# A change to a kernel

A Trainium2 kernel in raw Bass. Each change is traced through the code before it is run; then its result is given, and at the end why.

## The inputs

From the reference program:

~~~python
D_MODEL = 2048
BATCH = 1
SEQ = 256
DEPTH = 2
GDN_HEADS = 16
GDN_HEAD_DIM = 128
GDN_WIDTH = GDN_HEADS * GDN_HEAD_DIM
GDN_CHUNK = 64
CONV_K = 4
CONV_CH = 3 * GDN_WIDTH
SWA_Q_HEADS = 32
SWA_KV_HEADS = 4
SWA_HEAD_DIM = 64
SWA_GROUP = SWA_Q_HEADS // SWA_KV_HEADS
SWA_WIDTH = SWA_Q_HEADS * SWA_HEAD_DIM
SWA_KV_WIDTH = SWA_KV_HEADS * SWA_HEAD_DIM
WINDOW = 128
SWA_BLOCK = 128
ROPE_THETA = 10000.0
NORM_EPS = 1e-6
L2_EPS = 1e-6
SPLIT_SIZES = (CONV_CH, GDN_HEADS, GDN_HEADS, GDN_WIDTH,
               SWA_WIDTH, SWA_KV_WIDTH, SWA_KV_WIDTH, SWA_WIDTH,
               D_MODEL, D_MODEL)
IN_COLS = CONV_CH + 2 * GDN_HEADS + GDN_WIDTH + 2 * SWA_WIDTH + 2 * SWA_KV_WIDTH + 2 * D_MODEL
DEPTH_2 = 1
GRID_W = 64
D_ATTN = D_MODEL // 2
HEAD_DIM = 128
N_ATTN_HEADS = D_ATTN // HEAD_DIM
WIN_R = 8
WIN_C = 16
D_REC = D_MODEL - D_ATTN
REC_BLOCKS = 8
REC_BLOCK_W = D_REC // REC_BLOCKS
CONV_W = 4
C_RG = 8.0
D_IN_PROJ = 3 * D_ATTN + 2 * D_REC
D_PLE = 256
def setup_inputs(seed=0):
    out = dict(first_inputs(seed))
    for name, value in second_inputs(seed + 1).items():
        if name != "x":
            out[name + "_2"] = value
    return out
def setup_inputs(seed=0):
    import zlib
    import numpy as np
    out = dict(_drawn_inputs(seed))
    spreads = {}
    factors = {'norm_w': 3.577,
     'gdn_norm_w': 4.21,
     'swa_sinks': 8.0,
     'g_mix_pre_2': 2.748,
     'rpb_2': 8.0,
     'b_rg_a_2': 60.222,
     'b_rg_i_2': 30.931,
     'g_attn_out_2': 17.029,
     'g_rec_out_2': 16.956,
     'g_mix_post_2': 3.901,
     'g_ffn_pre_2': 3.738,
     'g_ffn_post_2': 18.267,
     'g_ple_pre_2': 32.152,
     'g_ple_post_2': 25.147,
     'conv_b_2': 4.267}
    for name, (base, spread) in spreads.items():
        noise = np.random.default_rng([zlib.crc32(name.encode()), seed]).standard_normal(out[name].shape)
        drawn = base * np.exp(spread * noise) if base else spread * noise
        out[name] = __import__('jax').numpy.asarray(drawn.astype(out[name].dtype))
    for name, factor in factors.items():
        out[name] = (out[name] * factor).astype(out[name].dtype)
    return out
~~~

## The kernel

This version passes the check below. Parts that the changes do not touch are left out, as marked.

~~~python
import itertools
from contextlib import ExitStack
import numpy as np
import concourse.bass as bass
from concourse import mybir
F32 = mybir.dt.float32
F32R = mybir.dt.float32r
I32 = mybir.dt.int32
ALU = mybir.AluOpType
ACT = mybir.ActivationFunctionType
AX = mybir.AxisListType
P = 128
# ... lines 13 to 17 left out
PAIRS = HEADS // 2
KV = 4
# ... lines 20 to 25 left out
Q_PRE, Q_GDN, Q_END, Q_SWA, Q_OUT = 1, 2 * PAIRS, 8, 2 * KV, 4
Q_LAYER = Q_PRE + Q_GDN + Q_END + Q_SWA + Q_END + Q_OUT
END_A, END_B = Q_PRE + Q_GDN, Q_PRE + Q_GDN + Q_END + Q_SWA
Q_NA, Q_RG, Q_MIX, Q_FF, Q_PLE = 6, 4, 4, 3 * FF_GROUPS, 4
Q_SECOND = LAYERS * Q_LAYER
N_Q = Q_SECOND + Q_NA + Q_RG + Q_MIX + Q_FF + Q_PLE
CONST_AT, CONST_N = {}, 0
for _name, _n in (("ident", 128), ("ones", 128), ("swap", 128), ("m_low", 128), ("m_up", 128),
# ... lines 34 to 49 left out
class Steps:
# ... lines 51 to 56 left out
    def sem(self, who):
        if who not in self.sems:
            self.sems[who] = self.ctx.enter_context(self.nc.semaphore(f"{self.stage}_{who}_done"))
        return self.sems[who]
# ... lines 61 to 64 left out
    def done(self, inst, who, step):
# ... lines 66 to 72 left out
        inst.then_inc(self.sem(who), 16 if who == "dma" else 1)
    def wait_runs(self, eng, who, runs):
        assert who in self.seeded, (self.stage, who)
        eng.wait_ge(self.sem(who), runs * len(self.places.get(who, [])) + 1)
    def seed(self, eng, who):
        if who in self.seeded:
            eng.sem_inc(self.sem(who), 1)
    def wait(self, eng, who, step, run=0):
        known = self.places.get(who, [])
        at = known.index(step) + 1 if step in known else 1
        unit = 16 if who == "dma" else 1
        eng.wait_ge(self.sem(who), (run * len(known) + at) * unit + (1 if who in self.seeded else 0))
def build_program(nc, places, x_t, c_t, pos, stream, ada, ple_w, ple_x, rg_w, rpb, consts, params, params2, out_t, until=None):
    ctx = ExitStack()
    with ctx:
        def sb(name, shape, dt=F32):
            return ctx.enter_context(nc.sbuf_tensor(name, shape, dt))
        def sem(name):
            return ctx.enter_context(nc.semaphore(name))
# ... lines 92 to 103 left out
        KR = sb("KR", [P, KV, T])
        VB = sb("VB", [P, 2, KV * 64])
# ... lines 106 to 114 left out
        B = PB[2:8]
        gm_more = sb("gm_more", [P, D])
        rows_d = nc.dram_tensor("rows_d", [2, HEADS, T], F32).ap()
        def const(name, a=0, b=None):
            at, n = CONST_AT[name]
            return C[:, at + a:at + (n if b is None else b)]
        def par(l, name, a=0, n=None):
            at, m = PAR_AT[name]
            return PAR[:, l, bass.ds(at + a, m if n is None else n)]
        def sec(name, a=0, n=None):
            at, m = SEC_AT[name]
            return SEC[:, bass.ds(at + a, m if n is None else n)]
        def ws(at, *shape, of=WS):
            n = int(np.prod(shape))
            v = of[:, at:at + n]
            if len(shape) == 2:
                v = v.rearrange("p (a b) -> p a b", b=shape[1])
            if len(shape) == 3:
                v = v.rearrange("p (a b c) -> p a b c", b=shape[1], c=shape[2])
            return v
        ident, ones = const("ident"), const("ones")
        Yf = Y[:].rearrange("p a b -> p (a b)")
        landed = [sem(f"raw{i}_landed") for i in range(4)]
        raw_used = sem("raw_used")
        hi_ready = sem("hi_ready")
        lo_ready = sem("lo_ready")
        half_used = sem("half_used")
        tile_ready = sem("tile_ready")
        tile_taken = sem("tile_taken")
        const_in = sem("const_in")
        mod_ready = sem("mod_ready")
        x_in = sem("x_in")
        out_done = sem("out_done")
        stages = []
        def stage(name, seeded=()):
            stages.append(Steps(nc, ctx, name, places, seeded))
            return stages[-1]
        def seed(eng, who):
            for S in stages:
                S.seed(eng, who)
        st_ada = stage("ada")
        st_apply, st_fin = stage("mod_norm"), stage("fin")
        st_n = [stage(f"norm{n}") for n in range(4)]
        st_p = [stage(f"post{n}") for n in range(3)]
        st_gm = stage("gate_sum")
        gm_in = [sem(f"gate_slab{i}_in") for i in range(3)]
        gm_used = sem("gate_slabs_used")
        st_setup = stage("setup")
        TILES = 180
        few_raw = ws(6656, KT, 2 * HEADS)
        st_pre = stage("pre")
        st_gdn = stage("gdn", seeded=("dve",))
        st_fr = stage("gdn_front")
# ... lines 168 to 174 stand in the diff
        ada_in = [sem(f"ada{i}_in") for i in range(4)]
        ada_used = sem("ada_used")
        zz_clear = sem("zz_clear")
        next_in = [sem(f"next_slab{i}_in") for i in range(5)]
        next_used = sem("next_slabs_used")
        st_stat, st_mod, st_next = stage("stat"), stage("mod"), stage("next_ada")
        ada_ring = [raw[:, n, :] for n in range(4)]
        ada_acc = [gm_more[:], ws(2 * D, D)]
        sq_of = ws(0, KT, T)
        cin = ws(0, 6, T + 3, of=Yf)
        cs = ws(1554, 6, T, of=Yf)
        zin = ws(3090, 2, T, of=Yf)
        Sst = ws(3602, 2, P, of=Yf)
        gb = ws(0, 2, 2, T)
        E = ws(1024, 3, 512)
        tok3 = ws(2560, 3, 512)
        Mm = ws(4096, 4, P)
        Mt = ws(4608, 4, P)
        Zz = ws(5120, 4, P)
        U = ws(5632, 4, P)
        WT = ws(6144, 2, P)
        Zq = ws(6400, T)
        n_of, t_of, tt_of, n_pair = ws(5632, P), ws(5760, P), ws(5888, P), ws(6016, P)
        of_unit = SEC_X[:, 4:8]
        zs = ws(6656, 2, T)
        ot, osq, tv = ws(2560, 2, T), ws(3072, 2, T), ws(3584, 2, T)
        cs2, tm2 = ws(0, 4, T, of=gm_more), ws(1024, 4, T, of=gm_more)
        def pe_half(pe, q, sbk, k, fill, bank, xh, xl, between=None, tiles=None, each=None):
            out = G[bank]
            pe.wait_ge(lo_ready, q * 8 + (2 * sbk + k + 1))
            if k == 0:
                pe.wait_ge(tile_taken, fill + 1)
            s = (2 * sbk + k) % 4
            for j in range(KT // 2):
                if j == KT // 4 and between:
                    between()
                kt = k * (KT // 2) + j
                if tiles and kt % 4 == 0:
                    tiles(kt // 4)
                if each:
                    each(kt)
                wh, wl = Wh[:, s, j * P:(j + 1) * P], Wl[:, s, j * P:(j + 1) * P]
                first, last = kt == 0, kt == KT - 1
                pe.matmul(out[:, 0:T], wh, xh[:, kt, :], start=first, stop=False)
                pe.matmul(out[:, 0:T], wh, xl[:, kt, :], start=False, stop=False)
                mm = pe.matmul(out[:, 0:T], wl, xh[:, kt, :], start=False, stop=last)
            mm.then_inc(half_used, 1)
        def pe_wide(pe, q, sbk, k, fill, bank, x, tiles=None):
            out = G[bank]
            pe.wait_ge(lo_ready, q * 8 + (2 * sbk + k + 1))
            if k == 0:
                pe.wait_ge(tile_taken, fill + 1)
            s = (2 * sbk + k) % 4
# ... lines 228 to 264 left out
        def dve_tile(dve, q, sbk, fill, bank, dst):
            dve.wait_ge(half_used, q * 8 + (2 * sbk + 2))
            dve.wait_ge(tile_taken, fill + 2)
            return dve.tensor_reduce(dst, G[bank][:, :].rearrange("p (x t) -> p t x", x=2), AX.X, ALU.add).then_inc(tile_taken, 1)
# ... lines 269 to 272 left out
            act.copy(Wh[:, n % 4, :], raw[:, (sbk + 2) % 4, k * (D // 2):(k + 1) * (D // 2)]).then_inc(hi_ready, 1)
        def dve_low(dve, q, sbk, k):
            n = 2 * sbk + 4 + k
            dve.wait_ge(hi_ready, q * 8 + n + 1)
            dve.tensor_tensor(Wl[:, n % 4, :], raw[:, (sbk + 2) % 4, k * (D // 2):(k + 1) * (D // 2)],
                              Wh[:, n % 4, :].bitcast(F32), ALU.subtract).then_inc(lo_ready, 1)
        def act_tile(act, q, sbk):
            act.wait_ge(half_used, q * 8 + (2 * sbk + 2))
        block = ctx.enter_context(nc.Block())
        @block.sync
        def _(sp):
            sp.dma_start(C[:], consts).then_inc(const_in, 16)
            sp.dma_start(PAR[:], params).then_inc(const_in, 16)
            sp.dma_start(SEC[:], params2).then_inc(const_in, 16)
            sp.dma_start(CA[:], c_t).then_inc(const_in, 16)
            sp.dma_start(Y[:, 0:1, :].bitcast(I32), pos).then_inc(const_in, 16)
            for n in range(4):
                sp.dma_start(ada_ring[n], ada[0, n * P:(n + 1) * P, 0:D]).then_inc(ada_in[n], 16)
            sp.dma_start(X[:], x_t).then_inc(x_in, 16)
            for n in range(4, 2 * KT):
                sp.wait_ge(ada_used, n - 3)
                sp.dma_start(ada_ring[n % 4], ada[0, n % KT * P:(n % KT + 1) * P, n // KT * D:(n // KT + 1) * D]).then_inc(ada_in[n % 4], 16)
            def front_block(l, s):
                first = l * (4 * Q_LAYER + 4)
                if s < 2:
                    sp.dma_start(raw[:, s, :], stream[first + 4 + s]).then_inc(landed[s], 16)
                else:
                    k2 = stream[first + 2 * s - 4:first + 2 * s - 2].rearrange("b p (k c) -> p k b c", c=P)
                    for b in range(2):
                        i = sp.dma_start(raw[:, s, :].rearrange("p (k b c) -> p k b c", b=2, c=64)[:, :, b, :], k2[:, :, b, 0:64])
                        i.then_inc(key_in[s - 2] if b == 0 else landed[s], 16)
            def few_slab(l):
                for x in range(2):
                    w = stream[l * (4 * Q_LAYER + 4) + 6 + x].rearrange("p (k c) -> p k c", c=P)
                    sp.dma_start(few_raw[:, :, x * HEADS:(x + 1) * HEADS], w[:, :, 0:HEADS]).then_inc(few_in, 16)
            few_slab(0)
            for s in range(4):
                sp.wait_ge(ada_used, 2 * KT - 3 + s)
                front_block(0, s)
            def quad(q, blocks, step=1):
                for s in range(4):
                    sp.wait_ge(lo_ready, q * 8 + (2 * s - 6))
                    sp.dma_start(raw[:, s, :], stream[blocks + step * s]).then_inc(landed[s], 16)
            def quads(first, last, past):
                with sp.Fori(first, last) as q:
                    quad(q, q * 4 + past)
            for l in range(LAYERS):
                q0, past = l * Q_LAYER, 4 * l + 4
                with sp.Fori(0, PAIRS) as i:
                    q, at = i * 2 + (q0 + Q_PRE), i * 8 + (4 * q0 + 4 * Q_PRE + past)
                    quad(q, at + 2)
                    for s in range(4):
                        sp.wait_ge(lo_ready, q * 8 + (8 + 2 * s - 6))
                        sp.dma_start(raw[:, s, :], stream[at + (6 + s) % 8]).then_inc(landed[s], 16)
# ... lines 327 to 333 stand in the diff
                        front_block(1, s)
                    sp.wait_ge(next_used, 4 * KT)
                    few_slab(1)
            quads(Q_SECOND, N_Q, 4 * LAYERS)
            for g in range(4):
                st_p[2].wait(sp, "dve", f"x{g}")
                sp.dma_start(out_t[:, 4 * g:4 * g + 4, :], X[:, 4 * g:4 * g + 4, :]).then_inc(out_done, 16)
            sp.wait_ge(out_done, 64)
        out_sq = [ws(1024, 4, T), ws(2048, 4, T)]
        LN_EXP, ROOTS = 6, 3
        def act_table(act, held):
            act.add_instruction(mybir.InstLoadActFuncSet(act_func_set_id=held, name=nc.get_next_instruction_name(), engine=mybir.EngineType.Activation, ins=[], outs=[]))
        def act_stat(act, run, first=False):
            S = st_stat
            if first:
                S.start("act")
                for g in range(4):
                    n = 3 if g == 3 else 4
                    S.done(act.activation(sq_of[:, 4 * g:4 * g + n, :], X[:, 4 * g:4 * g + n, :], ACT.Square), "act", f"sq{g}")
                S.done(act.activation(sq_of[:, KT - 1, :], X[:, KT - 1, :], ACT.Square), "act", "sq_last")
            act_table(act, LN_EXP)
            S.wait(act, "pe", "sum", run)
            S.done(act.activation(RS[:, 0, :], B[0][:, 0:T], ACT.Ln, bias=const("eps"), scale=1.0 / D), "act", "ln")
            S.wait(act, "act", "ln", run)
            S.done(act.activation(RS[:, 0, :], RS[:, 0, :], ACT.Exp, scale=-0.5, bias=const("zero")), "act", "rstd")
        def pe_stat(pe, run, g, sq):
            S = st_stat
            if g == 0:
                S.start("pe")
            S.wait(pe, "act", f"sq{g}", run)
            for j in range(4):
                if g == j == 3:
                    S.wait(pe, "act", "sq_last", run)
                i = pe.matmul(B[0][:, 0:T], ones, sq[:, j, :], start=g == 0 and j == 0, stop=g == 3 and j == 3)
            S.done(i, "pe", "sum" if g == 3 else f"sum{g}")
        def act_mod_norm(act, l):
            S = st_apply
            S.start("act")
            act.wait_ge(mod_ready, l * 2 + 1)
            for j in range(KT):
                S.wait(act, "dve", f"a{j}", l)
                S.done(act.activation(Hh[:, j, :], Y[:, j, :], ACT.Identity, bias=MOD[:, j:j + 1]), "act", f"hi{j}")
        def dve_mod_norm(dve, l):
            S = st_apply
            S.start("dve")
            st_stat.wait(dve, "act", "rstd", l)
            dve.wait_ge(mod_ready, l * 2 + 1)
            def low(j):
                S.wait(dve, "act", f"hi{j}", l)
                S.done(dve.scalar_tensor_tensor(Hl[:, j, :], Y[:, j, :], MOD[:, j:j + 1], Hh[:, j, :].bitcast(F32), ALU.add, ALU.subtract), "dve", f"lo{j}")
            for j in range(KT):
                S.done(dve.scalar_tensor_tensor(Y[:, j, :], X[:, j, :], NW[:, j:j + 1], RS[:, 0, :], ALU.mult, ALU.mult), "dve", f"a{j}")
                if j > 1:
                    low(j - 2)
# ... lines 388 to 411 left out
        def act_rstd(act, S, src, to, count, name, wait=None):
# ... lines 413 to 415 left out
            S.done(act.activation(RS[:, to, :], src, ACT.Ln, bias=const("eps"), scale=1.0 / count), "act", f"ln_{name}")
            S.wait(act, "act", f"ln_{name}")
            S.done(act.activation(RS[:, to, :], RS[:, to, :], ACT.Exp, scale=-0.5, bias=const("zero")), "act", name)
# ... lines 419 to 674 left out
        def pe_pre(pe, l):
            S, q, f = st_pre, l * Q_LAYER, l * TILES
# ... lines 677 to 703 left out
        def pe_keys(pe, l):
            S = st_pre
            pe.wait_ge(tile_taken, l * TILES + (4 + 2))
            S.done(pe.matmul(B[0][:, :], const("swap"), kx, start=True, stop=True), "pe", "swap")
        def act_pre(act, l):
            S, q, f = st_pre, l * Q_LAYER, l * TILES
# ... lines 710 to 747 left out
        def dve_pre(dve, l):
            S, q = st_pre, l * Q_LAYER
# ... lines 750 to 773 left out
        def dve_keys(dve, l):
            S = st_pre
            dve.wait_ge(tile_taken, l * TILES + (4 + 2))
            S.done(dve.tensor_tensor(kc, kx, ROPE[:, 0:1, :].to_broadcast([P, 2, T]), ALU.mult), "dve", "k_cos")
            S.wait(dve, "pe", "swap", l)
            S.done(dve.tensor_tensor(ks, B[0][:, :].rearrange("p (a b) -> p a b", b=T), ROPE[:, 1:2, :].to_broadcast([P, 2, T]), ALU.mult), "dve", "k_sin")
            S.wait(dve, "dve", "k_sin", l)
            for h in range(2):
                half = slice(64 * h, 64 * h + 64)
                for to in range(2):
                    S.done(dve.tensor_tensor(KR[64 * to:64 * to + 64, h::2, :], kc[half], ks[half], ALU.add), "dve", f"k_rot{h}{to}")
# ... lines 785 to 790 left out
        def tok(a, c, half=None):
            if half is not None:
                return TOK[:, a, :].rearrange("p (c h t) -> p c h t", h=2, t=2)[:, bass.ds(c, 1), :, half].rearrange("p c h -> p (c h)").unsqueeze(2).to_broadcast([P, 2, P])
# ... lines 794 to 810 left out
        def pe_gdn(pe, l, i, fresh, chain):
            S, F, q = st_gdn, st_fr, l * Q_LAYER + Q_PRE + 2 * i
# ... lines 813 to 827 left out
            def out_first():
# ... lines 829 to 834 left out
                S.done(m, "pe", "KV")
# ... lines 836 to 842 left out
            def before(n):
# ... lines 844 to 854 left out
                if LEVEL <= n < LEVEL + PACKED:
# ... lines 856 to 860 left out
                    S.done(pe.transpose(B[1][:, 0:P], t_of, ident), "pe", f"turn{s}")
# ... lines 862 to 916 left out
            for n in range(16):
# ... lines 918 to 920 left out
                pe_half(pe, q + b // 4, b % 4, k, l * TILES + 4 + i * 8 + b, b % 2, Hh, Hl, between=lambda: between(n))
        def act_gdn(act, l, i, fresh, chain):
            S, F, q = st_gdn, st_fr, l * Q_LAYER + Q_PRE + 2 * i
# ... lines 924 to 930 left out
            def work(n):
                if n == 0:
                    S.done(act.activation(zs, zin, ACT.Tanh, scale=0.5), "act", "tanh_z")
                    S.done(act.activation(gb[:, 0], gb[:, 0], ACT.Exp), "act", "exp_gc")
                if n == 1:
                    S.wait(act, "dve", "N1", r)
                    for i in range(4):
                        at = slice(32 * i, 32 * i + 32)
                        S.done(act.copy(n_of[at].rearrange("p (u c) -> p u c", u=4), u4(E[at, 1, :])[:, :, at]), "act", f"n_of{i}")
                if LEVEL <= n < LEVEL + PACKED:
                    s = 2 << (n - LEVEL)
                    S.wait(act, "pe", f"turn{s}", r)
                    S.done(act.copy(tt_of, B[1][:, 0:P]), "act", f"tt_of{s}")
                if n == LEVEL + 2:
                    for i in range(2):
                        at = slice(64 * i, 64 * i + 64)
                        S.done(act.copy(n_pair[at].rearrange("p (u c) -> p u c", u=4), u4(E[at, 1, :])[:, :, 64 * i + 32:64 * i + 64]), "act", f"n_pair{i}")
                if n == LEVEL + PACKED:
                    S.wait(act, "pe", "turn64", r)
                    S.done(act.copy(Mt[:], u4(B[2][:, :])), "act", "Mt")
                if n == SCAN:
                    S.wait(act, "pe", "U", r)
                    S.done(act.copy(U[:], u4(B[0][:, :])), "act", "U")
                if n == SCAN + 3:
                    S.wait(act, "pe", "o_second", r)
                    S.done(act.activation(osq, B[5][:, :].rearrange("p (a b) -> p a b", b=T), ACT.Square), "act", "osq")
                    S.done(act.copy(ot, B[5][:, :].rearrange("p (a b) -> p a b", b=T)), "act", "ot")
                if n == SCAN + 4:
                    act_table(act, LN_EXP)
                    S.wait(act, "pe", "ossq", r)
                    S.done(act.activation(osq, B[4][:, :].rearrange("p (a b) -> p a b", b=T), ACT.Ln, scale=1.0 / P, bias=const("eps")), "act", "o_ln")
                    S.wait(act, "act", "o_ln", r)
                    S.done(act.activation(osq, osq, ACT.Exp, scale=-0.5, bias=const("zero")), "act", "o_rs")
                if n == SCAN + 6:
                    S.wait(act, "dve", "o_out", r)
                    S.done(act.copy(Oh[:, bass.ds(c * 2, 2), :], ot), "act", "o_hi")
# ... lines 967 to 992 left out
            for n in range(16):
                if chain:
                    work(n)
# ... lines 996 to 999 left out
                if k and fresh:
# ... lines 1001 to 1003 left out
                    dst = cin[:, b, 3:3 + T] if b < 6 else zin[:, b - 6, :]
                    act.copy(dst, G[b % 2][:, 0:T]).then_inc(tile_taken, 1)
# ... lines 1006 to 1010 left out
            if fresh:
                act.wait_ge(tile_taken, l * TILES + 4 + i * 8 + 8 + 2)
# ... lines 1013 to 1044 left out
        def dve_gdn(dve, l, i, fresh, chain):
            S, F, q = st_gdn, st_fr, l * Q_LAYER + Q_PRE + 2 * i
# ... lines 1047 to 1053 left out
            def conv(m, taps):
                dst = cs2[:, m, :] if m < 4 else cs[:, m, :]
                dve.wait_ge(tile_taken, l * TILES + 4 + i * 8 + (m + 1) + 2)
                for t in taps:
                    w = par(l, "conv", i * 24 + m * 4 + t, 1)
                    if t == 0:
                        x = dve.tensor_scalar(dst, cin[:, m, 0:T], w, None, ALU.mult)
                    else:
                        F.wait(dve, "dve", f"conv{m}_{t - 1}", f)
                        x = dve.scalar_tensor_tensor(dst, cin[:, m, t:t + T], w, dst, ALU.mult, ALU.add)
# ... lines 1064 to 1086 left out
            def after(n):
# ... lines 1088 to 1097 left out
                if n == 1:
                    for m in range(2):
                        S.wait(dve, "pe", "k_tok", r)
                        half = slice(1 - m, 4, 2)
                        S.done(dve.tensor_tensor(u4(tok3[:, m, :])[:, half, :], u4(B[2][:, :])[:, half, :], tok((2, 4)[m], c, 1 - m), ALU.mult), "dve", f"kt{m}")
# ... lines 1103 to 1126 left out
                if n == SCAN:
                    S.wait(dve, "pe", "KV", r)
# ... lines 1129 to 1177 left out
        def end_at(l, half):
            return (l * Q_LAYER + (END_A, END_B)[half] + 2, l * TILES + (68, 132)[half] + 8)
        def pe_end(pe, l, half, tail=None):
            q, f = end_at(l, half)
            def ready(kt):
                if half == 0 and kt == KT - 2:
                    st_gdn.wait(pe, "dve", "o_lo", l * PAIRS + PAIRS - 1)
                if half and kt in (4, 10):
                    tail(16 if kt == 4 else 17)
                if half and kt >= KT - 4:
                    st_swa.wait(pe, "dve", f"lo{kt - KT + 4}", l * KV + KV - 1)
# ... lines 1189 to 1192 left out
            def gated(q, f, last=False):
                for b in range(4):
                    if last and half == 0 and b == 3:
# ... lines 1196 to 1198 left out
            with pe.Fori(0, 3) as j:
                gated(j + (q + 2), j * 4 + (f + 8))
            gated(q + 5, f + 20, last=True)
        def act_end(act, l, half):
            q, f = end_at(l, half)
            slabs = (act_gate_slabs, act_next_slabs)[half]
            if half == 0:
                st_gdn.wait(act, "dve", "o_lo", l * PAIRS + PAIRS - 1)
            else:
                st_swa.wait(act, "dve", "lo3", l * KV + KV - 1)
                st_y.start("act")
            slabs(act, l, -1)
            for b in range(24):
                if half and b == 23:
# ... lines 1213 to 1215 left out
                if half and b == 23:
# ... lines 1217 to 1231 left out
        def dve_end(dve, l, half):
            S = st_end[half]
            S.start("dve")
            q, f = end_at(l, half)
            slabs = (dve_gate_slabs, dve_next_slabs)[half]
            if half:
                st_y.start("dve")
            for b in range(24):
                late = b == 0 or half and b == 23
                if half and b == 23:
                    dve_y(dve, l, 0)
                dve_low(dve, q + b // 4, b % 4, 0)
                if half and b == 23:
# ... lines 1245 to 1247 left out
                if b < 8 or b % 2:
# ... lines 1249 to 1252 left out
                    if half == 0:
# ... lines 1254 to 1260 left out
                if half and b == 23:
# ... lines 1262 to 1266 left out
        qx, zx, qr, zsb = ws(0, 4, T), ws(1024, 4, T), ws(2048, 4, T), ws(3072, 4, T)
        Pm = [ws(4096, 2, 384), ws(4864, 2, 384)]
        qs = ws(0, 4, T, of=gm_more)
# ... lines 1270 to 1274 left out
        def pe_swa(pe, l, g, chain):
            S, q = st_swa, l * Q_LAYER + Q_PRE + Q_GDN + Q_END + 2 * g
            if chain:
                S.start("pe")
                c = g - 1
                r = l * KV + c
            def before(n):
                if n % 4 == 1 and n < 16:
                    t = n // 4
                    if t == 0:
                        st_rot.wait(pe, "act", "kg", r)
                        st_rot.wait(pe, "dve", "turned0", r)
                    else:
                        S.wait(pe, "dve", f"win{t - 1}", r)
                    if t == 2:
                        st_rot.wait(pe, "dve", "turned1", r)
# ... lines 1291 to 1298 left out
                    halves = [slice(64 * h, 64 * h + 64) for h in range(2)]
                    for h in range(2):
                        pe.matmul(B[4][halves[h], 0:P], vg[:, 0, :], PT[:, h, 0:P], start=True, stop=True)
                    for h in range(2):
                        pe.matmul(B[4][halves[h], P:2 * P], vg[:, 0, :], PT[:, h, P:2 * P], start=True, stop=False)
                    for h in range(2):
                        m = pe.matmul(B[4][halves[h], P:2 * P], vg[:, 1, :], PT[:, h, 2 * P:3 * P], start=False, stop=True)
                    S.done(m, "pe", f"pv{t}")
                if n % 4 == 0 and n:
                    t = n // 4 - 1
                    S.wait(pe, "dve", f"prob{t}", r)
                    for h in range(2):
                        for x in range(3):
                            m = pe.transpose(B[2 + h][:, x * P:(x + 1) * P], Pm[t % 2][:, h, x * P:(x + 1) * P], ident)
                    S.done(m, "pe", f"turn{t}")
            f0 = l * TILES + 100 + g * 8
            if not chain:
                pe_half(pe, q, 0, 0, f0, 0, Hh, Hl)
            for n in range(1, 16):
                if chain:
                    before(n)
                b, k = n // 2, n % 2
                pe_half(pe, q + b // 4, b % 4, k, f0 + b, b % 2, Hh, Hl)
            if isinstance(g, int) and g == KV:
                return before
            if chain:
                before(16)
            pe_half(pe, q + 2, 0, 0, f0 + 8, 0, Hh, Hl, between=(lambda: before(17)) if chain else None)
        def act_swa(act, l, g, chain):
            S, q = st_swa, l * Q_LAYER + Q_PRE + Q_GDN + Q_END + 2 * g
            if chain:
                S.start("act")
                c = g - 1
                r = l * KV + c
            def work(n):
                t = n // 4
                if n == 0:
                    S.done(act.activation(zsb, zx, ACT.Tanh, scale=0.5), "act", "tanh_z")
                    S.done(act.copy(vg, VB[:, :, bass.ds(c * 64, 64)]), "act", "vg")
                if n % 4 == 2 and n > 2:
                    S.wait(act, "dve", f"o{t - 1}", r)
                    S.done(act.copy(Oh[:, bass.ds(c * 4 + t - 1, 1), :].rearrange("p a b -> p (a b)"), of), "act", f"hi{t - 1}")
                if n % 4 == 2 and n < 16:
                    S.wait(act, "dve", f"negm{t}", r)
                    for h in range(2):
                        for x, (a, b) in enumerate(((0, 128), (128, 384))):
                            m = 2 * h + x
                            S.done(act.activation(Pm[t % 2][:, h, a:b], Pm[t % 2][:, h, a:b], ACT.Exp, scale=0.125,
                                                  bias=negm[:, m:m + 1], accum_out=den[:, m:m + 1]), "act", f"exp{t}_{m}")
                    S.done(act.activation(esink, esink, ACT.Exp), "act", f"esink{t}")
                if n % 4 == 0 and n:
                    t = n // 4 - 1
                    S.wait(act, "pe", f"turn{t}", r)
# ... lines 1352 to 1373 stand in the diff
                    if isinstance(g, int) and g == KV:
                        act.activation(gates8[:, b, :], G[b % 2][:, 0:T], ACT.Tanh, scale=0.5).then_inc(tile_taken, 1)
# ... lines 1376 to 1394 stand in the diff
                st_rot.done(act.copy(kg, KR[:, bass.ds(g, 1), :].rearrange("p a b -> p (a b)")), "act", "kg")
            if chain:
                work(18)
        def dve_swa(dve, l, g, chain):
            S, q = st_swa, l * Q_LAYER + Q_PRE + Q_GDN + Q_END + 2 * g
            if chain:
                S.start("dve")
                c = g - 1
                r = l * KV + c
            def before(n):
                t = n // 4
                if n == 0:
                    st_rot.wait(dve, "dve", "turned0", r)
                    S.wait(dve, "act", "vg", r)
                    S.done(dve.scalar_tensor_tensor(zsb, zsb, 1.0, zx, ALU.add, ALU.mult), "dve", "rot")
                if n % 4 == 1:
                    S.wait(dve, "pe", f"score{t}", r)
                    for h in range(2):
                        S.done(dve.tensor_tensor(Pm[t % 2][:, h, :], B[h][:, 0:384], const("win"), ALU.add), "dve", f"w{t}" if h == 0 else f"win{t}")
                    S.wait(dve, "dve", f"win{t}", r)
                    S.done(dve.tensor_reduce(mx[:, 0::2], Pm[t % 2][:, :, 0:128], AX.X, ALU.max), "dve", f"mxa{t}")
                    S.done(dve.tensor_reduce(mx[:, 1::2], Pm[t % 2][:, :, 128:384], AX.X, ALU.max), "dve", f"mxb{t}")
                    sink = par(l, "sinks", c * 8 + 2 * t, 2).unsqueeze(2).to_broadcast([P, 2, 2])
                    m4 = mx.rearrange("p (h x) -> p h x", x=2)
                    S.wait(dve, "dve", f"mxb{t}", r)
                    S.done(dve.scalar_tensor_tensor(m4, m4, 0.125, sink, ALU.mult, ALU.max), "dve", f"m{t}")
                    S.wait(dve, "dve", f"m{t}", r)
                    S.done(dve.tensor_tensor(esink.rearrange("p (h x) -> p h x", x=2), sink, m4, ALU.subtract), "dve", f"sm{t}")
                    S.done(dve.tensor_scalar(negm, mx, -1.0, None, ALU.mult), "dve", f"negm{t}")
                if n % 4 == 3:
                    S.wait(dve, "act", f"esink{t}", r)
                    S.done(dve.tensor_tensor(den, den, esink, ALU.add), "dve", f"den{t}")
                    S.wait(dve, "dve", f"den{t}", r)
                    S.done(dve.tensor_scalar(den, den, 2.0, None, ALU.mult), "dve", f"den2{t}")
                    S.wait(dve, "dve", f"den2{t}", r)
                    S.done(dve.reciprocal(den, den), "dve", f"rden{t}")
                    S.wait(dve, "dve", f"rden{t}", r)
                    for m in range(4):
                        a, b = ((0, 128), (128, 384))[m % 2]
                        x = dve.tensor_scalar(Pm[t % 2][:, m // 2, a:b], Pm[t % 2][:, m // 2, a:b], den[:, m:m + 1], None, ALU.mult)
                        S.done(x, "dve", f"prob{t}" if m == 3 else f"p{t}_{m}")
                if n % 4 == 2 and n > 2:
                    t -= 1
                    S.wait(dve, "pe", f"pv{t}", r)
                    if t:
                        S.wait(dve, "act", f"hi{t - 1}", r)
                        S.wait(dve, "dve", f"lo{t - 1}", r)
                    S.done(dve.tensor_tensor(of, B[4][:, 0:T], zsb[:, t, :], ALU.mult), "dve", f"o{t}")
            def after(n):
                if n % 4 == 2 and n > 2:
                    t = n // 4 - 1
                    S.wait(dve, "act", f"hi{t}", r)
                    at = bass.ds(c * 4 + t, 1)
# ... lines 1448 to 1454 stand in the diff
                R.done(dve.tensor_tensor(qr[:, two, :], qr[:, two, :], qs[:, two, :], ALU.add), "dve", f"turned{x}")
            for n in range(16):
                if chain:
                    before(n)
                if n or not chain:
                    late = 1 if chain else 0
# ... lines 1461 to 1469 stand in the diff
                dve_low(dve, q + 1, 3, 1)
                before(18)
                after(18)
        fin_sq, fin_acc = ws(1024, 4, 2, T), ws(3072, 2, T)
        def act_out(act, l):
            (st_fin if l else st_stat).start("act")
            q0 = END_B + Q_END
            def squares(j, a, b, name):
                act.wait_ge(tile_taken, l * TILES + 164 + 4 * j + b + 2)
                if j < 2 and l == 0:
                    st_next.wait(act, "pe", "sums0")
                elif j >= 2:
                    st_stat.wait(act, "pe", f"sum{j - 2}", l + 1)
                st_stat.done(act.activation(out_sq[j % 2][:, a:b, :], X[:, 4 * j + a:4 * j + b, :], ACT.Square), "act", name)
            def both(t):
                S = st_fin
                act.wait_ge(tile_taken, l * TILES + 164 + t + 3)
                if t > 3:
                    S.wait(act, "dve", f"acc{max(t - 4, 1)}")
                S.done(act.activation(fin_sq[:, t % 4, 0, :], X[:, t, :], ACT.Square), "act", f"sq{t}")
                S.done(act.activation(fin_sq[:, t % 4, 1, :], X[:, t, :], ACT.Square, scale=sec("final", t, 1)), "act", f"sqw{t}")
            for t in range(4 * Q_OUT):
                j, b = t // 4, t % 4
                act_cast(act, l * Q_LAYER + q0 + j, b, 0)
                act_next_slabs(act, l, 24 + t)
                act_cast(act, l * Q_LAYER + q0 + j, b, 1)
                if l:
                    if t:
                        both(t - 1)
                elif j and b == 1:
                    squares(j - 1, 0, 4, f"sq{j - 1}")
            if l:
                both(4 * Q_OUT - 1)
            else:
                squares(Q_OUT - 1, 0, 3, f"sq{Q_OUT - 1}")
                squares(Q_OUT - 1, 3, 4, "sq_last")
        def dve_out(dve, l):
            q0 = END_B + Q_END
            S = st_fin
            def both(t):
                S.wait(dve, "act", f"sqw{t}")
                if t == 1:
                    i = dve.tensor_tensor(fin_acc, fin_sq[:, 0], fin_sq[:, 1], ALU.add)
                else:
                    S.wait(dve, "dve", f"acc{t - 1}")
                    i = dve.tensor_tensor(fin_acc, fin_acc, fin_sq[:, t % 4], ALU.add)
                S.done(i, "dve", f"acc{t}")
            if l:
                S.start("dve")
                S.done(dve.tensor_tensor(NW[:], sec("final"), sec("mix_pre"), ALU.mult), "dve", "w")
                S.done(dve.memset(TOK[:, 0, 0:1], EPS2), "dve", "eps2")
            for t in range(4 * Q_OUT):
                q, f, b = l * Q_LAYER + q0 + t // 4, l * TILES + 164 + t, t % 4
# ... lines 1523 to 1539 left out
        def pe_out(pe, l):
            q0 = END_B + Q_END
            for j in range(Q_OUT):
                for b in range(4):
                    if j + b == 0:
                        pe_pair(pe, l * Q_LAYER + q0, l * TILES + 164, H, False,
                                lambda kt: st_y.wait(pe, "dve", f"lo{kt // 4}", l) if kt % 4 == 0 else None)
                    for k in range(2 if j or b > 1 else 0):
                        pe_half(pe, l * Q_LAYER + (q0 + j), b, k, l * TILES + (164 + j * 4 + b), b % 2, Hh, Hl)
# ... lines 1549 to 1592 left out
        Q2, F2 = Q_SECOND, LAYERS * TILES
        HN = D // 2 // P
        def pe_na(pe):
            S = st_na
            S.start("pe")
            for h in range(HN + 1):
# ... lines 1599 to 1606 left out
                for n in range(6):
# ... lines 1608 to 1617 left out
                    if h and n == 3:
# ... lines 1619 to 1622 left out
                        S.done(m, "pe", f"turn{h - 1}")
# ... lines 1624 to 1630 left out
        def act_na(act):
            S = st_na
            S.start("act")
            for h in range(HN + 1):
                x = (h - 1) % 2
                for n in range(6):
# ... lines 1637 to 1649 left out
                    if h and n == 4:
                        S.wait(act, "pe", f"turn{h - 1}")
# ... lines 1652 to 1686 left out
        def dve_na(dve):
            S = st_na
            S.start("dve")
            for h in range(HN + 1):
                for n in range(6):
                    if h and n == 0:
                        S.wait(dve, "pool", f"bias{h - 1}")
                        S.wait(dve, "pe", f"score{h - 1}")
                        if h > 1:
                            S.wait(dve, "pe", f"turn{h - 2}")
# ... lines 1697 to 1754 left out
        dead = CONST_AT["swap"][0]
# ... lines 1756 to 1769 left out
        def act_ple_load(act):
            S = st_ple
            S.start("act")
            for n, (dst, a, b) in enumerate(((gm_more[:].rearrange("p (a b) -> p a b", b=T), 0, 8), (low_ple, 8, 11), (ROPE[:], 11, 13), (vbt, 13, 15), (ple_last.unsqueeze(1), 15, 16))):
                S.done(act.dma_start(dst, ple_w[:, a:b, :]), "dma", f"ple_w{n}")
# ... lines 1775 to 1838 left out
        def act_rg(act, i, gemm, chain):
# ... lines 1840 to 1843 left out
            for b in range(4):
# ... lines 1845 to 1874 left out
                if chain and b == 1:
                    for m in range(2):
                        S.wait(act, "pe", f"gates{m}", r)
                        for x, dst in enumerate((ga_t, gi_t)):
                            for z in range(2):
                                S.done(act.activation(dst[:, 2 * m + z, :], B[2 * m + x][:, z * T:(z + 1) * T], ACT.Tanh, scale=0.5,
# ... lines 1881 to 1974 left out
        def pe_gu(pe, q, f, run):
            pair = isinstance(run, int)
# ... lines 1977 to 1999 left out
        def dve_gu(dve, q, f, run):
            st_gu.start("dve")
            for b in range(8):
                late = b == 0 and isinstance(run, int)
# ... lines 2004 to 2046 left out
        FSQ, FACC = ws(0, 2, 2, T), ws(1024, 2, T)
        def act_ff_square(act, h):
# ... lines 2049 to 2053 left out
            dst = FACC if h == 0 else FSQ[:, h % 2]
            S.done(act.activation(dst, Y[:, 2 * h:2 * h + 2, :], ACT.Square), "act", f"sq{h}")
# ... lines 2056 to 2271 left out
        def _(pool):
            seed(pool, "pool")
            for l in range(LAYERS):
                pool_gdn(pool, l, 0, True, False)
                with pool.Fori(1, PAIRS) as i:
# ... lines 2277 to 2284 left out
        def _(pe):
# ... lines 2286 to 2291 left out
            for l in range(LAYERS):
                pe_pre(pe, l)
                pe_gdn(pe, l, 0, True, False)
                with pe.Fori(1, PAIRS) as i:
# ... lines 2296 to 2299 left out
                with pe.Fori(1, KV) as g:
                    pe_swa(pe, l, g, True)
                pe_end(pe, l, 1, pe_swa(pe, l, KV, True))
# ... lines 2303 to 2305 left out
        def _(act):
# ... lines 2307 to 2313 left out
            for l in range(LAYERS):
# ... lines 2315 to 2317 left out
                with act.Fori(1, PAIRS) as i:
# ... lines 2319 to 2323 left out
                with act.Fori(1, KV) as g:
                    act_swa(act, l, g, True)
                act_swa(act, l, KV, True)
# ... lines 2327 to 2332 left out
        def _(dve):
# ... lines 2334 to 2343 left out
            for l in range(LAYERS):
# ... lines 2345 to 2347 left out
                with dve.Fori(1, PAIRS) as i:
# ... lines 2349 to 2354 left out
                with dve.Fori(1, KV) as g:
                    dve_swa(dve, l, g, True)
                dve_swa(dve, l, KV, True)
                st_swa.wait(dve, "dve", "lo3", l * KV + KV - 1)
# ... lines 2359 to 2368 left out
def constants():
# ... lines 2370 to 2377 left out
    put("swap", (i[:, None] ^ 32) == i[None, :])
# ... lines 2379 to 2395 left out
    half = np.float32(32)
    put("freq", (np.float32(10000.0) ** (-np.arange(32, dtype=np.float32) / half))[i % 32][:, None])
# ... lines 2398 to 2403 left out
def stream_of(x):
    out = []
    for l in range(LAYERS):
        w = np.asarray(x["w_in"][l])
        conv, beta, a, za, qb, kb, vb, zb, ga, gb = np.split(w, np.cumsum([6144, 16, 16, 2048, 2048, 256, 256, 2048, 2048]), axis=1)
        k2 = np.broadcast_to(kb.reshape(D, KV, 1, 64), (D, KV, 2, 64)).reshape(D, KV * P)
# ... lines 2410 to 2417 left out
        for g in range(KV):
# ... lines 2419 to 2479 left out
~~~

## The check

Each version is built for the chip and then run in the instruction-level simulator with its race detector on. The run must end, and the outputs must be finite and agree with the reference within bounds. A version can fail by a data race, a semaphore race, a deadlock, NaN or inf, wrong values, a read of memory that it has not written, or a refusal by the build. The simulator fills memory that was never written with NaN and refuses most reads of bytes that still belong to an earlier tile.

## Change 1, to the kernel above

~~~diff
--- before.py
+++ after.py
@@ -168,7 +168,7 @@
         st_end = [stage("end_a", seeded=("dve",)), stage("end_b", seeded=("dve",))]
         st_y = stage("y")
         st_swa, st_rot = stage("swa"), stage("swa_turn")
-        turned_in = [sem(f"turned_queries{x}_in") for x in range(2)]
+        turned_in = sem("turned_queries_in")
         st_na, st_rgset, st_rg = stage("na"), stage("rgset"), stage("rg", seeded=("pe", "dve"))
         st_gu, st_zero, st_ple = stage("gu", seeded=("dve",)), stage("zero"), stage("ple")
         key_in, few_in = [sem(f"key_half_in{n}") for n in range(2)], sem("few_in")
@@ -327,7 +327,11 @@
                 for e in (END_A, END_B):
                     for n, skip in enumerate((0, 8, 1, 9)):
                         quad(q0 + e + n, 4 * (q0 + e) + past + skip, 2)
-                    quads(q0 + e + 4, q0 + (e + Q_END + Q_SWA if e == END_A else Q_LAYER), past)
+                    quads(q0 + e + 4, q0 + (e + Q_END if e == END_A else Q_LAYER), past)
+                    if e == END_A:
+                        with sp.Fori(0, KV) as g:
+                            for half in range(2):
+                                quad(g * 2 + (q0 + e + Q_END + half), g * 8 + (4 * (q0 + e + Q_END) + past + (4, 0)[half]))
                 if l == 0:
                     for s in range(4):
                         sp.wait_ge(lo_ready, Q_LAYER * 8 + (2 * s - 6))
@@ -1352,22 +1356,24 @@
                     for h in range(2):
                         x = act.copy(PT[:, h, :], B[2 + h][:, 0:384])
                     S.done(x, "act", f"PT{t}")
-            def swap(x):
-                act.wait_ge(tile_taken, l * TILES + 100 + g * 8 + (4 + 2 * x + 1 + 3))
+            def swap():
+                act.wait_ge(tile_taken, l * TILES + 100 + g * 8 + (4 + 2))
                 for quarter in range(4):
                     to, of_ = 32 * quarter, 32 * (quarter ^ 1)
-                    act.dma_start(qs[to:to + 32, 2 * x:2 * x + 2, :], qx[of_:of_ + 32, 2 * x:2 * x + 2, :]).then_inc(turned_in[x], 16)
+                    act.dma_start(qs[to:to + 32], qx[of_:of_ + 32]).then_inc(turned_in, 16)
             for n in range(16):
                 if chain:
                     work(n)
                 b, k = n // 2, n % 2
                 if n < 15:
                     act_cast(act, q + b // 4, b % 4, k)
+                if n == 8 and not (isinstance(g, int) and g == KV):
+                    swap()
                 if k:
-                    if chain and b == 0:
+                    if chain and b in (0, 2):
+                        st_rot.wait(act, "dve", f"turned{1 if isinstance(g, int) and g == KV else b // 2}", r)
+                    if chain and b == 4:
                         S.wait(act, "dve", "rot", r)
-                    if isinstance(g, int) and g == KV and b == 2:
-                        st_rot.wait(act, "dve", "turned1", r)
                     act_tile(act, q + b // 4, b % 4)
                     if b == 0:
                         act.wait_ge(tile_taken, l * TILES + 100 + g * 8 + 2)
@@ -1376,19 +1382,15 @@
                         if n == 15:
                             act_cast(act, q + 1, 3, 1)
                         continue
-                    if b == 6 and chain:
-                        st_rot.wait(act, "dve", "turned1", r)
-                    dst = zx[:, b, :] if b < 4 else qx[:, b - 4, :]
+                    dst = qx[:, b, :] if b < 4 else zx[:, b - 4, :]
                     act.copy(dst, G[b % 2][:, 0:T]).then_inc(tile_taken, 1)
-                    if b == 5:
-                        swap(0)
-                    if b == 7:
-                        swap(1)
                     if n == 15:
+                        if chain:
+                            work(16)
                         act_cast(act, q + 1, 3, 1)
             if not isinstance(g, int) or g < KV:
                 act.wait_ge(tile_taken, l * TILES + 100 + g * 8 + 8 + 2)
-            if chain:
+            if chain and isinstance(g, int) and g == KV:
                 work(16)
             if not isinstance(g, int) or g < KV:
                 st_rot.start("act")
@@ -1448,7 +1450,7 @@
                     S.done(dve.tensor_tensor(Ol[:, at, :].rearrange("p a b -> p (a b)"), of, Oh[:, at, :].rearrange("p a b -> p (a b)").bitcast(F32), ALU.subtract), "dve", f"lo{t}")
             def rotated(x, turn):
                 R, two = st_rot, slice(2 * x, 2 * x + 2)
-                dve.wait_ge(turned_in[x], 64 * turn + 64)
+                dve.wait_ge(turned_in, 64 * turn + 64)
                 R.done(dve.tensor_tensor(qr[:, two, :], qx[:, two, :], ROPE[:, 0:1, :].to_broadcast([P, 2, T]), ALU.mult), "dve", f"cos{x}")
                 R.done(dve.tensor_tensor(qs[:, two, :], qs[:, two, :], ROPE[:, 1:2, :].to_broadcast([P, 2, T]), ALU.mult), "dve", f"sin{x}")
                 R.wait(dve, "dve", f"sin{x}", turn)
@@ -1461,9 +1463,9 @@
                     dve_low(dve, q + (n - late) // 8, (n - late) // 2 % 4, (n - late) % 2)
                 if chain:
                     after(n)
-                if chain and n == 2:
+                if chain and n == 4:
                     rotated(1, r)
-                if n == 14 and not (isinstance(g, int) and g == KV):
+                if n == 12 and not (isinstance(g, int) and g == KV):
                     st_rot.start("dve")
                     rotated(0, l * KV + g)
             if chain:
~~~

### Trace

1. The diff in order.
 - `turned_in` goes from two semaphores to one.
 - SP: the END_A `quads` call ends at `q0 + e + Q_END`, and a new Fori over KV streams each group's two quads with block offsets (4, 0).
 - `swap` becomes one set of four DMAs over all of `qs`/`qx`, issued at n == 8 with threshold `f0 + 4 + 2` (f0 = l*TILES + 100 + g*8).
 - ACT's waits inside `if k:` change: b in (0, 2) waits a `turned` step, b == 4 waits `rot`. The KV wait at b == 2 goes, and so does the b == 6 wait.
 - `dst` is now `qx` for b < 4 and `zx` after. `work(16)` moves before the last `act_cast`, except for KV.
 - DVE: `rotated` waits the single semaphore, `rotated(1, r)` moves from n == 2 to n == 4, and `rotated(0, ...)` from n == 14 to n == 12.

2. Stream order. The old block number was 4*q + past. With q = q0+e+Q_END+2g+half this is 8g + 4*half + 4*(q0+e+Q_END) + past. The new call gives +4 for half 0 and +0 for half 1, so the two halves swap. Quads g = 0..3 cover exactly Q_SWA = 8, and END_B still begins at its own q. The swap matches `dst`: what was b 4..7 (`qx`) is now b 0..3. The weights reach the right buffers.

3. Do the counts on `turned_in` hold? There are four DMAs of 16 per turn, 64 in all. The waits are 64*turn + 64: 64 at turn 0, 256 at turn 3, 512 at turn 7. Could the next turn's increments mix with an outstanding wait? The next swap is at ACT n = 8, after ACT waited `turned1` at n = 5, and that step follows DVE's second wait. The order holds in ordinary trips.

4. Does the swap read finished queries? Block b = 5 used threshold f0 + 8 in the old code, so b needs b + 3. The last query block is now b = 3, needing f0 + 6, and the new line asks `4 + 2` = 6. Its copy was issued at n = 7, ahead of n = 8. The DMA writes `qs`, whose last reader is the `turned1` add, waited at n = 5.

5. Are `qx` rewrites safe in trips g = 1..3? ACT at n = 1 waits `turned0` of r before writing qx[0]. That step follows the whole DMA wait and the cos0 read. At n = 5 it waits `turned1` before qx[2]. `zx` is rewritten from b = 4 after `rot`, which follows the last `zx` read. Closed.

6. Can trips g = 1..3 progress? ACT stops at n = 5 on `turned1`, which DVE issues at n = 4. DVE by then needs `esink0`, issued by ACT's `work(2)`, and `dve_low` index 3, whose cast ACT issued at n = 3. Both precede n = 5. DVE's `rotated(0)` at n = 12 needs the DMA issued at ACT n = 8. `qr[:, 0:2]` is overwritten at n = 12 after DVE's own wait for `score1` at n = 5. `qr[:, 2:4]` is overwritten at n = 4, after the previous trip's `score3` wait at n = 13. PE reads it at n = 9, after its `turned1` wait.

7. `work(16)` now sits at n = 15, before `act_cast(q + 1, 3, 1)`. It waits PE `turn3`, which PE issues in `before(16)` after its half 15. Half 15 needs lo_ready (q+1)*8 + 8, far behind the casts already made. `prob3` comes from DVE `before(15)`, needing `esink3` from `work(14)`. No loop here. `zx[:, 3]` is covered before the next trip's tanh by the retained wait `f0 + 8 + 2`.

8. The last trip, g = KV = 4 with chain true and r = l*4 + 3. The changed line reads `if chain and b in (0, 2): st_rot.wait(act, "dve", f"turned{1 if isinstance(g, int) and g == KV else b // 2}", r)`. The calls `act_swa(act, l, KV, True)` and `dve_swa(dve, l, KV, True)` pass the plain integer, so the name is `turned1` already at b = 0, that is at n = 1. Before it, ACT has issued `work(0)`, `act_cast` for n = 0, `work(1)` (empty) and `act_cast` for n = 1.

9. Who supplies `turned1` of run r? Only `rotated(1, r)`, now under `if chain and n == 4`. The six DVE steps cos0, sin0, turned0, cos1, sin1, turned1 put the threshold at 6r + 6; after the previous trip's `rotated(0)` the count is 6r + 3. With r = 3 it stands at 21 and 24 is asked. No earlier increment can meet it.

10. Can DVE get from n = 0 to n = 4 while ACT stands at n = 1?
 - n = 0: `before(0)` needs `turned0` and `vg`; both exist.
 - n = 1: `score0` needs `kg` and `turned0` at PE, both available; `dve_low` index 0 uses the cast of n = 0.
 - n = 2: `dve_low` index 1 waits hi_ready q*8 + 6, met by the cast at ACT n = 1.
 - n = 3: `before(3)` does `S.wait(dve, "act", f"esink{t}", r)` with t = 0. `esink0` is issued in ACT's `work(2)`, under `n % 4 == 2 and n < 16`, which stands after the wait at n = 1. DVE stops here.
 Even without that wait, `dve_low` index 2 asks hi_ready q*8 + 7, and the cast for n = 2 is also behind ACT's wait.

11. Could another engine break the cycle? `esink0` has ACT as its only producer, and `turned1` has DVE. The DMAs of `turned_in` for r finished earlier, so they do not help. ACT(n=1) waits on DVE(n=4); DVE(n=3) waits on ACT(n=2). The loop closes on every schedule. The old code waited `turned1` at b = 2 with `rotated(1)` at n = 2, and `esink0` and casts 2 to 5 preceded that wait.

12. Weighing: trips g = 0..3 show ordered buffers and consistent counts, so no earlier failure is visible there. Where `gates8` lies is left out and does not alter the cycle. The forecast is a hang in layer 0, on the KV trip of the window attention, with ACT on `turned1` and DVE on `esink0`.

Verdict before the run: it deadlocks (chance of passing: 3 in 100).

### Result

The version deadlocked.

~~~text
DeadlockException: Deadlock detected!
simulate(): machine quiescent with 38 timeline(s) still parked — deadlock:
  core 0 I-23292: parked on SemWait { wait: SyncWait { sync_type: semaphore, id: 157, ant_name: Some("swa_turn_dve_done"), wait_mode: sem_ge_imm, wait_value: Some(24), wait_reg: None }, receive_overhead_ns: 4 }
  core 0 I-29113: parked on SemWait { wait: SyncWait { sync_type: semaphore, id: 160, ant_name: Some("swa_act_done"), wait_mode: sem_ge_imm, wait_value: Some(97), wait_reg: None }, receive_overhead_ns: 7 }
  core 0 I-414: parked on SemWait { wait: SyncWait { sync_type: semaphore, id: 106, ant_name: Some("lo_ready"), wait_mode: sem_ge_imm, wait_value: Some(272), wait_reg: None }, receive_overhead_ns: 0 }
[cut]
~~~

## Trying a fix

Steps 8 to 11 found it: I-23292 asks `swa_turn_dve_done` 24, ACT's early `turned1`. I-29113 asks `swa_act_done` 97, likely DVE's `esink0`. The repair moves ACT's last-trip `turned1` to b == 2 and keeps the old b == 0 `rot` guard for `gates8`.

~~~diff
--- before.py
+++ after.py
@@ -1372,6 +1372,6 @@
                 if k:
                     if chain and b in (0, 2):
-                        st_rot.wait(act, "dve", f"turned{1 if isinstance(g, int) and g == KV else b // 2}", r)
-                    if chain and b == 4:
+                        st_rot.wait(act, "dve", f"turned{b // 2}", r)
+                    if chain and b == (0 if isinstance(g, int) and g == KV else 4):
                         S.wait(act, "dve", "rot", r)
                     act_tile(act, q + b // 4, b % 4)
~~~

At n = 1 the last trip now asks for `turned0`, count 21, and `rot`, both available by DVE n = 0. ACT then issues `esink0` and casts 2 to 4 before asking for 24 at n = 5, so DVE reaches `rotated(1, r)` at n = 4. The old last-trip guards return at the same blocks. The remaining risk is a race or wrong value in later parts that the deadlock hid, with the layout of `gates8` left out. Chance of passing: 88 in 100.

The patched version passed the check.

The count 97 is exactly `esink0` of r = 3: ACT has 30 steps per run, and `esink0` is the seventh, so 3 * 30 + 7 = 97. The run confirms that the last trip ends; the patched version was not run on a chip. It cures the fault and keeps the change. Breaking the cycle needs only `turned{b // 2}`. Change 1 had moved the `rot` wait to b == 4, so the patch does not keep the guard at b == 0 but moves it back there for the last trip, a precaution over the left-out `gates8`. Cast 5, which the try does not count, also precedes the wait at n = 5.

## Why change 1 failed

In the last trip, each engine's wait precedes the only increment that the other needs. Before the change ACT asked for `turned1` at b == 2, behind `work(2)`, and DVE produced it at n == 2, ahead of its own wait for `esink0`. The Trainium skill's page on debugging hangs lists unsatisfiable semaphore waits as a cause of hangs, so a chip would hang too (not run there).

The trace in hindsight. The trace's verdict was right, and steps 8 to 11 decided it. Step 12 noted that the place of `gates8` is left out, and the cycle did not depend on it. The patched version keeps the single `turned_in`, the one `swap()` and the moved `work(16)`, so the points examined in steps 2 to 7 raised no report in the simulator.

To carry over. When a change moves a producer later in one engine's loop or a wait earlier in another's, walk the engines involved trip by trip, the special last trip separately, and check that nothing the producer needs depends on getting past that wait.
